# A change to a kernel

A Trainium2 kernel in raw Bass. Each change is traced through the code before it is run; then its result is given, and at the end why.

## The inputs

From the reference program:

~~~python
D_MODEL = 1024
BATCH = 1
SEQ = 1024
DEPTH = 1
N_MIXERS = 2
EPS = 1e-6
ATT_Q_HEADS = 16
ATT_KV_HEADS = 4
ATT_GROUP = ATT_Q_HEADS // ATT_KV_HEADS
ATT_HEAD_DIM = 64
WINDOW = 128
ATT_BLOCK = 128
REL_BUCKETS = 32
REL_MAX_DIST = 128
RET_HEADS = 4
RET_QK_DIM = D_MODEL // RET_HEADS
RET_V_DIM = 2 * RET_QK_DIM
RET_CHUNK = 128
ROPE_BASE = 10000.0
FFN_HIDDEN = -(-8 * D_MODEL // (3 * 256)) * 256
CHUNK = 64
N_MOD = 6
M_HEADS = 4
M_QK_DIM = 128
M_V_DIM = 256
M_QK_WIDTH = M_HEADS * M_QK_DIM
M_V_WIDTH = M_HEADS * M_V_DIM
CONV_WIDTH = 4
A_HEADS = 8
Q_LORA = 384
KV_LORA = 256
QK_NOPE = 128
QK_ROPE = 64
V_HEAD = 128
A_V_WIDTH = A_HEADS * V_HEAD
ROPE_THETA = 10000.0
Q_BLOCK = 128
N_BRANCHES = 2
IN_SIZES = (M_QK_WIDTH, M_QK_WIDTH, M_V_WIDTH, M_V_WIDTH, M_HEADS, M_HEADS,
            Q_LORA, KV_LORA, QK_ROPE, N_BRANCHES * D_MODEL)
D_IN = sum(IN_SIZES)
IN_SPLIT_POINTS = tuple(sum(IN_SIZES[:i + 1]) for i in range(len(IN_SIZES) - 1))
N_GROUPS = 4
def setup_inputs(seed=0):
    out = dict(first_inputs(seed))
    for name, value in second_inputs(seed + 1).items():
        if name != "x":
            out[name + "_2"] = value
    return out
def setup_inputs(seed=0):
    import zlib
    import numpy as np
    out = dict(_drawn_inputs(seed))
    spreads = {}
    factors = {'att_sink': 64.0,
     'mix_norm_pre': 3.931,
     'mix_norm_post': 2.864,
     'ffn_norm_pre': 2.675,
     'ffn_norm_post': 3.423,
     'mod_b_2': 3.458,
     'norm1_g_2': 8.0,
     'conv_b_2': 8.0,
     'igate_b_2': 64.0,
     'fgate_b_2': 7.545,
     'q_norm_g_2': 8.0,
     'kv_norm_g_2': 8.0,
     'w_uq_2': 3.751,
     'norm2_g_2': 5.39,
     'b_group_2': 7.762,
     'b_router_2': 8.0,
     'final_norm_g_2': 7.517}
    for name, (base, spread) in spreads.items():
        noise = np.random.default_rng([zlib.crc32(name.encode()), seed]).standard_normal(out[name].shape)
        drawn = base * np.exp(spread * noise) if base else spread * noise
        out[name] = __import__('jax').numpy.asarray(drawn.astype(out[name].dtype))
    for name, factor in factors.items():
        out[name] = (out[name] * factor).astype(out[name].dtype)
    return out
~~~

## The kernel

This version passes the check below. Parts that the changes do not touch are left out, as marked.

~~~python
from contextlib import ExitStack
import numpy as np
import concourse.bass as bass
from concourse import mybir
F32 = mybir.dt.float32
F32R = mybir.dt.float32r
I32 = mybir.dt.int32
U32 = mybir.dt.uint32
ACT = mybir.ActivationFunctionType
ALU = mybir.AluOpType
AX = mybir.AxisListType
P = 128
D = 1024
KD = D // P
S = 1024
# ... lines 16 to 23 left out
A_AT = X_AT + 32 * KIB
B_AT = A_AT + 64 * KIB
# ... lines 26 to 30 left out
class Chip:
    def __init__(self, nc, ctx):
        self.nc, self.sems = nc, []
        self.psum = ctx.enter_context(nc.psum_tensor("psum", [P, 8, HALF], F32))
        at = C_AT
        self.ones = self.place("ones", [P, P], F32, at)
        self.ident = self.place("ident", [P, P], F32, at + 512)
# ... lines 38 to 41 left out
        self.eps = self.place("eps", [P, 1], F32, at + 2176)
        self.x = self.place("x_res", [P, KD, S], F32, X_AT)
    def place(self, name, shape, dt, at):
        return self.nc.alloc_sbuf_tensor_at(name, shape, dt, offset=at)
    def sem(self, name):
# ... lines 47 to 52 stand in the diff
        self.nc.all_engine_barrier()
    def weights(self, name, kw, raw_at=None):
        at = W_AT if raw_at else W_AT + 8 * kw
        raw = self.place(name + "_w_raw", [P, 2, kw], F32, raw_at or W_AT)
# ... lines 57 to 62 stand in the diff
        self.chip, self.w_dram, self.cond_at, self.mod_at, self.COLS, self.slots = chip, w_dram, cond_at, mod_at, cols, slots
        if slots == 2:
            self.w = [chip.place(f"{name}_w{u}", [P, KD, cols], F32, at) for u, at in enumerate(places)]
        else:
            self.w = (chip.place(name + "_w0", [P, self.SPLIT, cols], F32, places[0]),
# ... lines 68 to 71 left out
    def on_sp(self, sp, j, u):
# ... lines 73 to 86 left out
    def on_dve(self, dve, j, u):
# ... lines 88 to 106 left out
    def turn(self, pe, t, slot):
        pe.wait_ge(self.summed, KD * t + KD + KD * self.slots)
        n = self.COLS // P
        for m in range(n):
            mm = pe.matmul(self.chip.psum[:, 4, ds(n * t + m)], self.acc[:, slot, m * P:(m + 1) * P], self.chip.ones[:, 0:1],
                           start=True, stop=True)
        mm.then_inc(self.turned, 1)
    def on_pe(self, pe, j, u):
# ... lines 115 to 128 left out
def rstd_steps(chip, name, width, n, bank, summed, out):
    nc = chip.nc
    root, done = (chip.sem(f"{name}_{s}") for s in ("root", "done"))
    sums = chip.psum[:, bank:bank + n // HALF, :].rearrange("p h t -> p (h t)")
    def on_dve(dve):
# ... lines 134 to 136 left out
    def on_act(act):
        act.wait_ge(summed, 1)
        nc.scalar.activation(out[:], sums, ACT.Sqrt, scale=1.0 / width, bias=chip.eps[:, 0:1]).then_inc(root, 1)
    return on_dve, on_act
def norm_modulate(chip, name, xs, n_k, n, load_x=None, update=None, gain=None, scale_col=None, shift_col=None,
                  hi=None, lo=None, store_x=None, whole=None, beside=None):
# ... lines 143 to 158 left out
    def full(k):
        return whole[:, k, :] if whole is not None else ring[k % 4][:]
# ... lines 161 to 167 left out
    def free_ring(engine, k):
        if whole is None and k >= 4:
            engine.wait_ge(q["hi"], k - 3)
            engine.wait_ge(q["lo"], k - 3)
    with nc.Block() as block:
        @block.sync
        def _(sp):
            if beside:
                beside[0](sp)
            if load_x is not None:
                for u in range(4):
                    sp.dma_start(xs[:, 2 * u:2 * u + 2, :], load_x[:, 2 * u:2 * u + 2, :]).then_inc(x_in[u], 16)
            if store_x is not None:
# ... lines 181 to 183 left out
        def _(pe):
            if update:
                for h in range(nh):
                    mm = nc.tensor.matmul(chip.psum[:, 2 + h, :], chip.ones[:], y_acc[:, h * HALF:(h + 1) * HALF], start=True, stop=True)
                mm.then_inc(y_summed, 1)
            if gain is None:
                return
            if beside:
                beside[1](pe)
            for i in range(pairs):
# ... lines 194 to 197 left out
                for h in range(nh):
                    mm = nc.tensor.matmul(chip.psum[:, h, :], chip.ones[:], ring[2 * i % 4][:, h * HALF:(h + 1) * HALF],
# ... lines 200 to 202 left out
        def _(act):
            if update:
                act1(act)
            if gain is None:
                return
            for k in range(n_k):
                if load_x is not None:
# ... lines 210 to 218 left out
            for k in range(n_k):
                if k % 2 == 0:
                    act.wait_ge(q["t"], k + 1)
                    free_ring(act, k)
                    if scale_col is not None:
# ... lines 224 to 227 left out
                if whole is None:
# ... lines 229 to 231 left out
        def _(dve):
            if gain is not None:
                if scale_col is not None:
# ... lines 235 to 256 left out
            if gain is None:
# ... lines 258 to 262 left out
            if beside:
                beside[2](dve)
            dve2(dve)
            dve.wait_ge(q["coef"], 1)
            for k in range(n_k + 2):
                if k < n_k:
# ... lines 269 to 272 left out
                    if k % 2 == 1:
                        dve.wait_ge(q["t"], n_t)
                        free_ring(dve, k)
                        if scale_col is not None:
                            nc.vector.tensor_scalar(full(k), tt[k % 4][:], coef[:, k:k + 1],
                                                    chip.mod[:, shift_col + k:shift_col + k + 1], ALU.mult, ALU.add).then_inc(q["full_d"], 1)
                        else:
                            nc.vector.tensor_scalar(full(k), tt[k % 4][:], coef[:, k:k + 1], None, ALU.mult).then_inc(q["full_d"], 1)
# ... lines 281 to 287 stand in the diff
    n_kc = n_k // chunks
    w_raw, w_hi, w_lo = chip.weights(name, n_kc * P, raw_at)
    w_in = [chip.sem(f"{name}_w_in{u}") for u in range(2)]
    hi_made, lo_made, used = chip.sem(name + "_w_hi_made"), chip.sem(name + "_w_lo_made"), chip.sem(name + "_used")
    first_lo = chip.sem(name + "_first_lo")
    per = 2 * chunks
    own_first = halves is not None and halves.splits and halves.pair
# ... lines 295 to 297 left out
    tail = chunks * (n_m - 2 * (n_pairs - 1))
    def pairs(engine, body, unroll=False):
        if unroll:
# ... lines 301 to 306 left out
    def tiles(engine, j, steps, work):
        for u in range(steps // chunks):
            work(engine, j, u, sums(u), used, chunks * (2 * j + u + 1) + 2)
    with nc.Block() as block:
        @block.sync
        def _(sp):
# ... lines 313 to 316 left out
            def body(j, is_last, steps):
                for v in range(steps):
# ... lines 319 to 322 left out
                    if on_sp and v % chunks == chunks - 1:
                        on_sp(sp, j, v // chunks)
            pairs(sp, body)
            if "sp" in end:
                end["sp"](sp)
        @block.scalar
        def _(act):
# ... lines 330 to 333 left out
            if halves and halves.splits:
                halves.on_act(act, lambda slot=0: split(slot, slot, 16))
            else:
                split(0, 0, 16)
                if halves:
                    halves.on_act(act)
            if "act" in start:
                start["act"](act)
            def body(j, is_last, steps):
                for v in range(steps):
                    if not (is_last and v == steps - 1) and not (own_first and isinstance(j, int) and j == 0 and v == 0):
                        split((v + 1) % 2, per * j + v + 1, 16 * (chunks * j + (v + 1) // 2 + 1))
                    if on_act and v % chunks == chunks - 1:
                        u = v // chunks
                        on_act(act, j, u, sums(u), used, chunks * (2 * j + u + 1) + 2)
            pairs(act, body, unroll)
            if "act" in end:
                end["act"](act)
        @block.gpsimd
        def _(pool):
            if "pool" in start:
                start["pool"](pool)
            def body(j, is_last, steps, first=False):
                for v in range(steps):
# ... lines 358 to 364 left out
                    if on_pool and v % chunks == chunks - 1:
                        u = v // chunks
                        on_pool(pool, j, u, sums(u), used, chunks * (2 * j + u + 1) + 2)
# ... lines 368 to 371 left out
            if "pool" in end:
                end["pool"](pool)
        @block.vector
        def _(dve):
# ... lines 376 to 378 left out
            if halves and halves.splits:
                halves.on_dve(dve, split_first)
            else:
                split_first()
                if halves:
                    halves.on_dve(dve)
            if "dve" in start:
                start["dve"](dve)
            if on_dve:
                pairs(dve, lambda j, is_last, steps: tiles(dve, j, steps, on_dve), unroll)
            if "dve" in end:
                end["dve"](dve)
# ... lines 391 to 396 stand in the diff
                for v in range(steps):
                    u, c = v // chunks, v % chunks
                    pe.wait_ge(lo_made, per * j + v + 3)
                    if c == 0:
                        banks_read(pe, j, u)
                    for k in range(n_kc):
                        for p3, (w, a) in enumerate(((w_hi, hi), (w_hi, lo), (w_lo, hi))):
                            if first:
                                halves.on_pe(pe, u, k, p3)
                            for h in range(nh):
                                mm = nc.tensor.matmul(chip.psum[:, 2 * u + h, :], w[:, v % 2, k * P:(k + 1) * P],
                                                      (a[u] if isinstance(a, tuple) else a)[:, c * n_kc + k, h * HALF:(h + 1) * HALF],
                                                      start=(c == 0 and k == 0 and p3 == 0),
                                                      stop=(c == chunks - 1 and k == n_kc - 1 and p3 == 2))
                    mm.then_inc(used, 1)
                    if on_pe and c == chunks - 1:
                        on_pe(pe, j, u)
            if own_first:
                halves.first_pair(pe, w_hi, w_lo, hi, lo, lo_made, used)
                for j in range(1, n_pairs):
                    body(j, j == n_pairs - 1, tail if j == n_pairs - 1 else per)
            elif halves:
# ... lines 419 to 422 left out
            else:
                pairs(pe, body, unroll)
            if "pe" in end:
                end["pe"](pe)
def tile_of(t, i):
    return t[:, ds(i), :].rearrange("p m t -> p (m t)")
def project(chip, name, w_dram, n_k, hi, lo, n, y, acc, post_gain, gate_col, chunks=1, raw_at=None, load_x=None, beside=None, halves=None,
            spill=None, other=None):
# ... lines 431 to 435 left out
    def start_sp(sp):
        if beside:
            beside.start_sp(sp)
    def start_pe(pe):
        if beside:
            beside.start_pe(pe)
    def end_dve(dve):
# ... lines 443 to 445 left out
        if beside:
            beside.end_dve(nc.vector)
    def end_pe(pe):
        if beside:
            beside.end_pe(pe)
    y_ring = [chip.place(f"{name}_y{u}", [P, n], F32, FREE_AT + (7 + 4 * u) * KIB) for u in range(2)] if spill is not None else None
    y_sent = [chip.sem(f"{name}_y_sent{u}") for u in range(2)]
    def end_act(act):
        if spill is not None:
            for u in range(2):
                act.wait_ge(y_sent[u], 16 * KD // 2)
    def on_pe(pe, j, u):
        if beside:
            beside.on_pe(pe, j, u)
        if other:
            other.on_pe(pe, 2 * j + u)
    def end_sp(sp):
        if load_x is not None:
            sp.dma_start(chip.x[:], load_x).then_inc(x_in, 16)
            sp.wait_ge(x_in, 16)
    def start_act(act):
        act.sem_inc(copied, 2)
        if gate_col is not None:
            act.wait_ge(coef_made, 1)
    def on_act(act, j, u, sums, used, done):
# ... lines 471 to 473 left out
        if gate_col is None:
            nc.scalar.copy(tile_of(y, 2 * j + u), sums).then_inc(copied, 1)
        elif spill is None:
# ... lines 477 to 483 left out
        if other:
            other.on_act(act, 2 * j + u)
    def start_dve(dve):
        if gate_col is not None:
# ... lines 488 to 490 left out
    def on_dve(dve, j, u, sums, used, done):
        if beside:
            beside.on_dve(nc.vector, j, u)
        dve.wait_ge(squared, 2 * j + u + 1)
        dve.wait_ge(added, 2 * j + u + 1)
        nc.vector.tensor_tensor(acc[:], acc[:], sq[1 - u][:], ALU.add).then_inc(added, 1)
        if other:
            other.on_dve(dve, 2 * j + u)
    gemm(chip, name, w_dram, KD, n_k, hi, lo, n, lambda pe, j, u: pe.wait_ge(copied, 2 * j + u + 1),
# ... lines 500 to 506 stand in the diff
    def __init__(self, chip, y, y_acc, gate_col, post_gain, gain, scale_col, shift_col, hi, lo):
        self.chip, self.y, self.y_acc, self.gate_col, self.post_gain = chip, y, y_acc, gate_col, post_gain
        self.gain, self.scale_col, self.shift_col, self.hi, self.lo = gain, scale_col, shift_col, hi, lo
        self.rstd_y = chip.place("fn_rstd_y", [P, 2, HALF], F32, FREE_AT + 4 * KIB)
        self.rstd = chip.place("fn_rstd", [P, HALF], F32, FREE_AT + 8 * KIB)
# ... lines 512 to 520 left out
        return self.chip.x[:, k, half * HALF:(half + 1) * HALF]
    def start_pe(self, pe):
        chip = self.chip
        for h in range(2):
            pe.matmul(chip.psum[:, 4 + h, :], chip.ones[:], self.y_acc[:, h * HALF:(h + 1) * HALF], start=True, stop=True)\
                .then_inc(self.y_summed, 1)
# ... lines 527 to 532 stand in the diff
            act.wait_ge(self.y_summed, h + 1)
            act.activation(self.rstd_y[:, h, :], chip.psum[:, 4 + h, :], ACT.Sqrt, scale=1.0 / D, bias=chip.eps[:, 0:1]).then_inc(self.y_root, 1)
        split_first()
        for k in range(KD):
            act.wait_ge(self.x_new, k + 1)
            if k >= 2:
# ... lines 539 to 563 left out
    def on_dve(self, dve, split_first):
# ... lines 565 to 590 left out
    def on_pe(self, pe, slot, k, part):
        if slot == 0 and part < 2:
            pe.wait_ge((self.hi_made, self.lo_made)[part], k + 1)
class SecondNorm:
    def __init__(self, chip, gain, scale_col, shift_col, out):
        self.chip, self.gain, self.scale_col, self.shift_col, self.out = chip, gain, scale_col, shift_col, out
# ... lines 597 to 602 left out
    def on_act(self, act, m):
# ... lines 604 to 609 left out
    def on_dve(self, dve, m):
# ... lines 611 to 632 left out
    def on_pe(self, pe, m):
        if m == 4:
            pe.wait_ge(self.added, 7)
            self.chip.nc.tensor.matmul(self.chip.psum[:, 5, :], self.chip.ones[:], self.out[:, 0, :], start=True, stop=True)\
                .then_inc(self.summed, 1)
class FirstUpdate:
    AT = 2
    def __init__(self, chip, acc, y_dram):
        self.chip, self.acc, self.y_dram = chip, acc, y_dram
        self.ring = [chip.place(f"fu_y{u}", [P, HALF], F32, FREE_AT + (5 + 4 * u) * KIB) for u in range(2)]
        self.t = chip.place("fu_t", [P, HALF], F32, FREE_AT + 7 * KIB)
        self.rstd = chip.place("fu_rstd", [P, HALF], F32, FREE_AT + 11 * KIB)
        self.summed, self.root, self.inverted, self.t_made, self.x_new = \
            (chip.sem("fu_" + s) for s in ("summed", "root", "inverted", "t_made", "x_new"))
# ... lines 647 to 652 stand in the diff
    def on_act(self, act, j):
        k = j - self.AT
        if 0 <= k < KD:
            if k >= 2:
                act.wait_ge(self.t_made, k - 1)
            act.dma_start(self.ring[k % 2][:], self.y_dram[k, :, :]).then_inc(self.y_in[k % 2], 16)
    def on_dve(self, dve, j):
# ... lines 660 to 672 left out
class NormInPlace:
    def __init__(self, chip, gain, scale_col, shift_col, x_dram):
        self.chip, self.gain, self.scale_col, self.shift_col, self.x_dram = chip, gain, scale_col, shift_col, x_dram
# ... lines 676 to 683 left out
    def on_act(self, act, m):
# ... lines 685 to 694 left out
    def on_dve(self, dve, m):
# ... lines 696 to 719 left out
    def on_pe(self, pe, m):
        if m == 4:
            pe.wait_ge(self.added, 7)
            self.chip.nc.tensor.matmul(self.chip.psum[:, 5, :], self.chip.ones[:], self.acc[:], start=True, stop=True)\
                .then_inc(self.summed, 1)
class LastNorm:
# ... lines 726 to 729 left out
        self.chip, self.y, self.y_acc, self.gain, self.scale_col, self.shift_col = chip, y, y_acc, gain, scale_col, shift_col
# ... lines 731 to 745 left out
    def first_pair(self, pe, w_hi, w_lo, hi, lo, w_lo_made, used):
        chip, mm_ = self.chip, self.chip.nc.tensor.matmul
        def products(u, k, h, start, stop, waits=None):
            for p3, (w, a) in enumerate(((w_hi, hi), (w_hi, lo), (w_lo, hi))):
                if waits is not None and p3 < 2:
# ... lines 751 to 754 left out
        def early(steps):
            for n in steps:
                pe.wait_ge(self.early_hi, n + 1)
                pe.wait_ge(self.early_lo, n + 1)
                for u in range(2):
# ... lines 760 to 765 stand in the diff
            mm_(chip.psum[:, 5, :], chip.ones[:], self.sq[k % 4][:], start=(k == 0), stop=(k == KD - 1)).then_inc(self.used, 1)
        early(range(2, KD))
        for u in range(2):
            for k in range(KD):
                mm = products(u, k, 1, k == 0, k == KD - 1, (self.hi_made, self.lo_made))
            mm.then_inc(used, 1)
    def on_act(self, act, split):
        chip = self.chip
# ... lines 774 to 801 left out
    def on_dve(self, dve, split_first):
        chip, v = self.chip, self.chip.nc.vector
# ... lines 804 to 838 left out
def ffn(chip, w_in_dram, w_out_dram, mod_w_dram, att_y, att_acc, y_dram, x_dram):
# ... lines 840 to 842 left out
    for half in range(2):
# ... lines 844 to 865 left out
        def on_act(act, j, u, sums, used, done):
# ... lines 867 to 870 left out
            elif half == 1:
                update.on_act(act, j)
# ... lines 873 to 877 left out
        def on_dve(dve, j, u, sums, used, done):
# ... lines 879 to 888 left out
            elif half == 1:
                update.on_dve(dve, j)
        gemm(chip, nm + "i", w_in_dram, 2 * KF, KD, h_hi, h_lo, HALF,
             lambda pe, j, u: pe.wait_ge((silu_made, gated_made)[u], j + 1),
             on_act=on_act, on_dve=on_dve, start={"act": start_act, "dve": start_dve, "pe": start_pe}, halves=first, unroll=half == 1)
        later = LaterModulation(chip, nm + "m", mod_w_dram[8 * half:8 * half + 8, :, :], KD, (6 + 3 * half) * KD,
                                (B_AT + 56 * KIB, A_AT + 27 * KIB))
        if half == 0:
            project(chip, "ff0o", w_out_dram, KF, g_hi, g_lo, HALF, None, acc0, chip.gains[:, 3, :], 40, chunks=2,
                    raw_at=A_AT + 16 * KIB, beside=later, spill=y_dram, other=SecondNorm(chip, chip.gains[:, 2, :], 32, 24, whole))
    acc1 = chip.place("ff1_yacc", [P, HALF], F32, FREE_AT + 14 * KIB)
    y = chip.place("ff1_y", [P, KD, HALF], F32, A_AT)
    project(chip, "ff1o", w_out_dram, KF, g_hi, g_lo, HALF, y, acc1, chip.gains[:, 3, :], 40, chunks=2, raw_at=A_AT + 16 * KIB,
            beside=later, other=NormInPlace(chip, chip.gains[:, 4, :], 56, 48, x_dram))
# ... lines 903 to 907 left out
def token_major(chip, pe, a_hi, a_lo, w_hi, w_lo, n_k, width, before, summed, bank=0):
    nc = chip.nc
    for n in range(NB):
        before(n)
        for k in range(n_k):
            for p3, (a, w) in enumerate(((a_hi, w_hi), (a_hi, w_lo), (a_lo, w_hi))):
                mm = nc.tensor.matmul(chip.psum[:, bank + n % 2, 0:width], a[:, k, n * P:(n + 1) * P],
# ... lines 915 to 937 left out
def opening(chip, A, h_hi, h_lo, v, bias, bias_table_dram, weights):
# ... lines 939 to 968 left out
    with nc.Block() as block:
# ... lines 970 to 998 left out
        def _(pool):
            nc.gpsimd.memset(chip.ones[:], 1.0).then_inc(q["made"], 1)
            nc.gpsimd.memset(chip.eps[:], EPS).then_inc(q["made"], 1)
            nc.gpsimd.memset(chip.ident[:], 0.0).then_inc(q["zeroed"], 1)
            pool.wait_ge(q["zeroed"], 1)
            nc.gpsimd.affine_select(out=chip.ident[:], in_=chip.ident[:], compare_op=ALU.not_equal,
# ... lines 1005 to 1011 left out
        def _(pe):
            pe.wait_ge(q["made"], 3)
            for i in range(KD // 2):
                pe.wait_ge(q["paired"], i + 1)
                for n in range(2):
                    mm = nc.tensor.matmul(chip.psum[:, n, :], chip.ones[:], half(ring[2 * i % 4], n),
# ... lines 1018 to 1025 left out
                for n in range(2):
                    mm = nc.tensor.matmul(chip.psum[0:1, 2 + n, :], chip.act_c[:, k:k + 1], half(w_sc[:, k, :], n),
                                          start=(k == 0), stop=(k == KD - 1))
            mm.then_inc(q["sc_rows"], 1)
            pe.wait_ge(q["sc_row"], 1)
            for m in range(KD):
# ... lines 1032 to 1042 stand in the diff
            for k in range(KD):
                pe.wait_ge(q["hi"], k + 1)
                pe.wait_ge(q["lo"], k + 1)
                for n in range(NB):
                    for p3, (a, w) in enumerate(((h_hi, v_hi), (h_hi, v_lo), (h_lo, v_hi))):
# ... lines 1048 to 1136 left out
def band_attention(chip, weights, sink_dram, h_hi, h_lo, bias, v, y):
# ... lines 1138 to 1164 left out
    with nc.Block() as block:
# ... lines 1166 to 1254 left out
        def _(pe):
# ... lines 1256 to 1262 left out
                                                  start=(k == 0 and p3 == 0), stop=(k == KD - 1 and p3 == 2))
                mm.then_inc(projected, 1)
            def body(g, more):
                pe.wait_ge(scaled, NU * g + 2)
                project_tile(g, 1)
# ... lines 1268 to 1273 stand in the diff
                        if p < 2:
                            pe.wait_ge(qk_ready, 3 * g + 2 + m)
                        pe.wait_ge(logits, NU * g + 2 * p + 2)
                        for i in range(2):
# ... lines 1278 to 1283 stand in the diff
                        i, nk = t % HPG, band(t // HPG)[1]
                        pe.wait_ge(probs, NU * g + t + 2)
                        pe.wait_ge(pt_made, NU * g + t + 1)
                        for c in range(nk):
                            mm = nc.tensor.transpose(chip.psum[:, 6 + t % 2, c * P:(c + 1) * P],
                                                     pr[:, i, 1 + c * P:1 + (c + 1) * P], chip.ident[:])
# ... lines 1290 to 1304 left out
                    if n >= 0 and p % 2 == 0:
                        pe.wait_ge(scaled, NU * g + HPG * n + HPG + 2)
                        pe.wait_ge(y_written, NB * g + n + 1)
                        for c in range(2):
                            mm = nc.tensor.transpose(chip.psum[:, 2 + n % 2, c * P:(c + 1) * P],
                                                     o_tm[:, n % 2, c * P:(c + 1) * P], chip.ident[:])
# ... lines 1311 to 1315 left out
class Halves:
    splits = False
    def __init__(self, chip, name, y, hi, lo, n_k, slot=0):
        self.nc, self.y, self.hi, self.lo, self.n_k, self.slot = chip.nc, y, hi, lo, n_k, slot
        self.hi_made, self.lo_made = chip.sem(name + "_hi_made"), chip.sem(name + "_lo_made")
    def on_act(self, act):
        for k in range(self.n_k):
            self.nc.scalar.copy(self.hi[:, k, :], self.y[:, k, :]).then_inc(self.hi_made, 1)
    def on_dve(self, dve):
# ... lines 1325 to 1328 left out
    def on_pe(self, pe, slot, k, part):
# ... lines 1330 to 1334 left out
def latents(chip, A, h_hi, h_lo, lat, ckv_hi, ckv_lo, key_hi, key_lo, table, sums, weights, halves):
    nc = chip.nc
    KEY, GATES, CQ = KV_K, KV_K + 1, KV_K + 2
    raw_at = B_AT + 40 * KIB
# ... lines 1339 to 1351 left out
    def on_act(act, j, u, sums, used, done):
# ... lines 1353 to 1367 left out
    def on_dve(dve, j, u, sums, used, done):
# ... lines 1369 to 1400 left out
    def on_pe(pe, j, u):
        m = 2 * j + u
        if m == KEY:
            pe.wait_ge(q["paired"], 1)
            for h in range(2):
                mm = nc.tensor.matmul(chip.psum[:, 4 + h, :], chip.ones[:], sq[0][:, h * HALF:(h + 1) * HALF], start=True, stop=True)
# ... lines 1407 to 1412 left out
    gemm(chip, "lat", A["w_lat"], N_LAT, KD, h_hi, h_lo, S, lambda pe, j, u: pe.wait_ge(q["copied"], 2 * j + u + 1),
         on_act=on_act, on_dve=on_dve, on_pe=on_pe, start={"act": start_act},
         raw_at=raw_at, halves=halves, unroll=True)
# ... lines 1416 to 1441 left out
def latent_attention(chip, weights, cq_raw, cq_sums, cq, ckv, table, key, y):
# ... lines 1443 to 1472 left out
    with nc.Block() as block:
# ... lines 1474 to 1609 left out
        def _(pe):
# ... lines 1611 to 1624 left out
            def turn_o(h, b):
                pe.wait_ge(scaled, NB * h + b + 3)
                pe.wait_ge(y_written, NB * h + b + 2)
                nc.tensor.transpose(chip.psum[:, 7, (b % 2) * P:(b % 2 + 1) * P], o_tm[:, b % 2, :],
                                    chip.ident[:]).then_inc(o_turned, 1)
            def body(h, first, more):
                for u in range(NB + 4):
# ... lines 1632 to 1647 left out
                    if 0 <= t < NB:
# ... lines 1649 to 1652 left out
                        for c in range(t + 1):
                            mm = nc.tensor.transpose(chip.psum[:, 4 + c // 4, (c % 4) * P:(c % 4 + 1) * P],
                                                     pr[:, t % 2, c * P:(c + 1) * P], chip.ident[:])
# ... lines 1656 to 1677 left out
            for i in range(2 * NB):
# ... lines 1679 to 1687 left out
                if i == 1:
                    for part in range(2):
                        for n in range(2):
                            mm = nc.tensor.matmul(chip.psum[:, 4 + n, :], chip.ones[:], cq_sums[part][:, n * HALF:(n + 1) * HALF],
# ... lines 1692 to 1701 left out
class GateRows:
    ONE, LI, F, T, B, G, M = range(7)
    def __init__(self, chip, gates, bias_dram, rows_dram, g_cols):
        self.chip, self.gates, self.bias_dram, self.rows_dram, self.g_cols = chip, gates, bias_dram, rows_dram, g_cols
# ... lines 1706 to 1714 left out
    def on_act(self, act, j, u):
# ... lines 1716 to 1737 left out
    def on_dve(self, dve, j, u):
# ... lines 1739 to 1757 left out
    def end_pe(self, pe):
        n = XH * NB
        pe.wait_ge(self.g_in, 16)
        pe.transpose(self.chip.psum[:, 7, 0:n], self.g_blocks[:], self.chip.ident[0:n, 0:n]).then_inc(self.g_turned, 1)
# ... lines 1762 to 1764 left out
def mlstm(chip, w_dram, wv_dram, conv_dram, rows_dram, g_cols, h_hi, h_lo, y, sums_dram):
# ... lines 1766 to 1810 left out
    with nc.Block() as block:
# ... lines 1812 to 1916 left out
        def _(dve):
# ... lines 1918 to 1948 left out
            with dve.Fori(0, XH) as h:
# ... lines 1950 to 1976 left out
                        nc.vector.tensor_tensor(wsum[:, c, t0:t0 + w], wsum[:, c, t0:t0 + w], wt[:, u % 2, 0:w],
                                                ALU.add).then_inc(s_["added"], 1)
                    if 4 <= u < 4 + len(FINISH):
                        FINISH[u - 4](h, 0)
                for finish in FINISH:
# ... lines 1982 to 1987 stand in the diff
                    for k in range(KD):
                        for p3, (w, a) in enumerate(((w_hi, h_hi), (w_hi, h_lo), (w_lo, h_hi))):
                            for s in range(2):
                                mm = nc.tensor.matmul(chip.psum[:, 2 * (m % 2) + s, :], w[:, m % 2, k * P:(k + 1) * P],
                                                      a[:, k, s * HALF:(s + 1) * HALF],
# ... lines 1993 to 1999 left out
                token_major(chip, pe, h_hi, h_lo, v_hi, v_lo, KD, VW,
                            lambda n: pe.wait_ge(s_["v_ready"], NB * h + n - 1) if n >= 2 else None, s_["v_summed"], bank=4)
# ... lines 2002 to 2007 left out
                for u in range(NU + 1):
# ... lines 2009 to 2015 left out
                    if u >= 1:
# ... lines 2017 to 2020 left out
                        for i in range(XV):
                            mm = nc.tensor.matmul(chip.psum[:, 2 + 3 * c + i, t0:t0 + w], v[:, j, i * P:(i + 1) * P],
                                                  wt[:, x % 2, 0:w], start=(j == 0), stop=(j == 4 * c + 3))
                        mm.then_inc(s_["applied"], 1)
                        if j == 4 * c + 3:
# ... lines 2026 to 2031 stand in the diff
    mix = chip.place(name + "_mix", [P, 2, S], F32, FREE_AT + 4 * KIB)
    part = chip.place(name + "_part", [P, S], F32, FREE_AT + 12 * KIB)
    th_made, mixed, part_in, stored, added = (chip.sem(f"{name}_{x}") for x in ("th_made", "mixed", "part_in", "stored", "added"))
    def on_act(act, j, u, sums, used, done):
        if u == 0:
# ... lines 2037 to 2046 left out
        if beside:
            beside.on_act(act, j, u)
    def on_dve(dve, j, u, sums, used, done):
# ... lines 2050 to 2061 left out
        if beside:
            beside.on_dve(dve, j, u)
    def end_dve(dve):
        if beside:
            beside.end_dve(dve)
    def end_pe(pe):
        if beside:
            beside.end_pe(nc.tensor)
    def start_dve(dve):
        if beside:
            beside.start_dve(nc.vector)
# ... lines 2073 to 2077 left out
    def start_sp(sp):
        if beside:
            beside.start_sp(sp)
        if not last:
            sp.sem_inc(stored, 16)
    def end_sp(sp):
        if not last:
            sp.wait_ge(stored, 16 * (KD + 1))
# ... lines 2086 to 2092 stand in the diff
    acc = chip.place("go_acc", [P, S], F32, FREE_AT + 4 * KIB)
    sq = [chip.place(f"go_sq{u}", [P, S], F32, FREE_AT + (8 + 4 * u) * KIB) for u in range(2)]
    halved, added, squared, summed = (chip.sem("go_" + x) for x in ("halved", "added", "squared", "summed"))
    x_in = [chip.sem(f"go_x_in{u}") for u in range(2)]
    def start_sp(sp):
        for u in range(2):
            sp.sem_inc(x_in[u], 16)
    def on_sp(sp, j, u):
        m = 2 * j + u
        sp.wait_ge(halves.lo_made, m + 1)
# ... lines 2103 to 2106 left out
    def on_act(act, j, u, sums, used, done):
# ... lines 2108 to 2116 left out
    def on_dve(dve, j, u, sums, used, done):
        dve.wait_ge(used, done)
        dve.wait_ge(x_in[u], 16 * j + 32)
        nc.vector.scalar_tensor_tensor(tile_of(chip.x, 2 * j + u), sums, coef[:, ds(2 * j + u)], tile_of(chip.x, 2 * j + u),
                                       ALU.mult, ALU.add).then_inc(added, 1)
        dve.wait_ge(squared, 2 * j + u + 1)
# ... lines 2123 to 2129 stand in the diff
N_MORE = (TOPK * S - NE) // P
N_BLK = NE + N_MORE
N_OUT = G + NE
FAR = 1000.0
def norm_route(chip, gain, scale_col, shift_col, wr_dram, br_dram, h, h_tm_dram, x_tm, slot_w, more_rows, token_ids,
# ... lines 2135 to 2153 left out
    both = chip.place("ro_both", [P, TOPK, NB, NE], F32, FREE_AT + 9 * KIB)
# ... lines 2155 to 2182 left out
    with nc.Block() as block:
# ... lines 2184 to 2225 left out
        def _(pe):
            def turn(t):
# ... lines 2228 to 2230 left out
                for k in range(KD):
                    mm = nc.tensor.transpose(chip.psum[:, 4 + 2 * (t % 2) + k // 4, (k % 4) * P:(k % 4 + 1) * P],
                                             src[:, k, i * P:(i + 1) * P], chip.ident[:])
                mm.then_inc(q["turned"], 1)
            for n in range(2):
                nc.tensor.matmul(chip.psum[:, n, :], chip.ones[:], half(squares[0], n), start=True, stop=False)
                nc.tensor.matmul(chip.psum[:, n, :], chip.ones[:], half(squares[1], n), start=False, stop=True)\
                    .then_inc(q["summed"], 1)
            pe.wait_ge(q["diag_made"], 1)
            for n in range(2):
                mm = nc.tensor.matmul(chip.psum[:, 2 + n, :], chip.ones[:], diag[:, 4 * n:4 * n + 4, :].rearrange("p k t -> p (k t)"),
# ... lines 2242 to 2254 left out
            for i in range(NB):
                mm = nc.tensor.transpose(chip.psum[:, 0, i * N_OUT:(i + 1) * N_OUT], lgt[:, i * P:(i + 1) * P],
                                         chip.ident[0:N_OUT, 0:N_OUT])
# ... lines 2258 to 2265 left out
            nc.tensor.matmul(chip.psum[:, 1, 0:NB * NE], chip.ones[:], o32[:, 3, :, :].rearrange("p t e -> p (t e)"),
                             start=False, stop=True)
            nc.tensor.matmul(chip.psum[:, 2, 0:NE], chip.ones[:], csum[:, :, NB - 1], start=True, stop=True)\
# ... lines 2269 to 2279 left out
        def _(act):
# ... lines 2281 to 2291 left out
            nc.scalar.activation(warm[:], chip.ones[:, 0:1], ACT.Sqrt)
# ... lines 2293 to 2316 left out
        def _(dve):
# ... lines 2318 to 2324 left out
            v.tensor_tensor(diag, chip.ident[:].rearrange("p (o t) -> p o t", o=1).broadcast_to([P, KD, P]),
# ... lines 2326 to 2368 left out
            v.tensor_tensor(o32[:, 3, :, :], csum[:].rearrange("p e t -> p t e"), m, ALU.subtract).then_inc(q["before"], 1)
# ... lines 2370 to 2380 left out
            link(v.tensor_tensor_scan(c32[:, 2, :], chip.ones[:, 0:NE], c32[:, 0, :], 0.0,
# ... lines 2382 to 2428 left out
        for _ in range(2):
# ... lines 2430 to 2468 left out
def experts_programs(chip, raw, xg, h_tm_dram, sums_dram, more_rows, token_ids, slot_w, weights, in_blk, of_blk, combine):
# ... lines 2470 to 2505 left out
    def on_sp(sp, route):
# ... lines 2507 to 2515 left out
        combine.on_sp(sp)
    def on_pool(pool):
# ... lines 2518 to 2538 left out
                raw.load_more_d(nc.gpsimd, i + 2, more_rows[:, n:n + 1])
            if i >= 1:
                store(i - 1)
        store(LAST)
        pool.wait_ge(stored[0], 16 * ((N_BLK + 1) // 2))
        pool.wait_ge(stored[1], 16 * (N_BLK // 2))
# ... lines 2545 to 2550 stand in the diff
                pe.wait_ge(q["x_lo_made"], i)
            for k in range(KD):
                mm = nc.tensor.transpose(chip.psum[:, 2 + k // 4, (k % 4) * P:(k % 4 + 1) * P], xg[i % 3][:, k * P:(k + 1) * P],
                                         chip.ident[:])
            mm.then_inc(q["x_turned"], 1)
# ... lines 2556 to 2582 left out
        def turn_a(i):
            pe.wait_ge(q["a_made"], i + 1)
            for n in range(DC):
                mm = nc.tensor.transpose(psum_a(i)[:, n * P:(n + 1) * P], a_tm[:, n * P:(n + 1) * P], chip.ident[:])
# ... lines 2587 to 2602 left out
    def on_act(act):
# ... lines 2604 to 2656 left out
        combine.on_act(act)
    def on_dve(dve, t_stored):
# ... lines 2659 to 2707 left out
        combine.on_dve(dve)
    return {"sp": on_sp, "pool": on_pool, "pe": on_pe, "act": on_act, "dve": on_dve}
class Combine:
    def __init__(self, chip, x_tm, gate_r, sums_dram, final_dram, out_dram):
        self.chip, self.x_tm, self.gate_r, self.sums_dram, self.final_dram, self.out_dram = \
# ... lines 2713 to 2726 left out
    def on_sp(self, sp):
# ... lines 2728 to 2735 left out
    def on_act(self, act):
        nc, st = self.chip.nc, self.st
        nc.scalar.activation(self.warm[:], self.chip.ones[:, 0:1], ACT.Sqrt)
# ... lines 2739 to 2746 left out
    def on_dve(self, dve):
# ... lines 2748 to 2772 left out
def two_blocks(nc, A):
    with ExitStack() as ctx:
        chip = Chip(nc, ctx)
# ... lines 2776 to 2778 left out
        part = nc.dram_tensor("merged_part", [KD, P, S], F32).ap()
        decay_rows = nc.dram_tensor("decay_rows", [3, XH, S], F32).ap()
        h_tm = nc.dram_tensor("h_token_major", [S, D], F32).ap()
        sums = nc.dram_tensor("expert_sums", [S, D], F32).ap()
# ... lines 2783 to 2796 left out
        project(chip, "wo", A["wo"], KD, att_s[0], att_s[1], S, y, y_acc, None, None, load_x=x_view,
                beside=LaterModulation(chip, "wom", A["mod_w1"], 0, 2 * KD, (A_AT, A_AT + 16 * KIB), cols=512, slots=2),
                halves=Halves(chip, "band_s", att, att_s[0], att_s[1], KD))
# ... lines 2800 to 2818 left out
        merge(chip, "ga", A["w_merge_a"], h, branch_s, None, part, last=False,
              halves=Halves(chip, "la_s", branch, branch_s[0], branch_s[1], KD, slot=1),
              beside=GateRows(chip, lat[:, 0, :], A["gate_bias"], decay_rows, g_cols))
        mlstm(chip, A["w_ml"], A["w_mlv"], A["conv"], decay_rows, g_cols, h[0], h[1], branch, sums)
        merged = chip.place("merged", [P, KD, S], F32, X_AT)
        merge(chip, "gm", A["w_merge_m"], h, branch_s, merged, part, last=True,
              halves=Halves(chip, "ml_s", branch, branch_s[0], branch_s[1], KD, slot=1))
        merged_s = pair("merged_s", A_AT)
        squares = gated_output(chip, A["w_out"], merged_s[0], merged_s[1], 64, x_mid,
                     halves=Halves(chip, "me_s", merged, merged_s[0], merged_s[1], KD))
# ... lines 2829 to 2845 left out
def layouts(I):
    def feature_tiles(w, chunks=1):
        n_k, n_m = w.shape[0] // P // chunks, w.shape[1] // P
        return w.reshape(chunks, n_k, P, n_m, P).transpose(3, 0, 2, 1, 4).reshape(n_m * chunks, P, n_k * P)
# ... lines 2850 to 2894 left out
    return {
# ... lines 2896 to 2904 left out
        "wo": feature_tiles(I["att_w_o"][0]),
# ... lines 2906 to 2933 left out
~~~

## The check

Each version is built for the chip and then run in the instruction-level simulator with its race detector on. The run must end, and the outputs must be finite and agree with the reference within bounds. A version can fail by a data race, a semaphore race, a deadlock, NaN or inf, wrong values, a read of memory that it has not written, or a refusal by the build. The simulator fills memory that was never written with NaN and refuses most reads of bytes that still belong to an earlier tile.

## Change 1, to the kernel above

~~~diff
--- before.py
+++ after.py
@@ -47,6 +47,9 @@
         s = self.nc.alloc_semaphore(name=name)
         self.sems.append(s)
         return s
+    def keep_busy(self, n, bank=7):
+        for _ in range(n):
+            self.nc.tensor.matmul(self.psum[:, bank, 0:P], self.ident[:], self.ones[:], start=True, stop=True)
     def renew_semaphores(self):
         self.nc.clear_and_free_semaphores(self.sems)
         self.sems = []
@@ -57,6 +60,7 @@
         hi = self.place(name + "_w_hi", [P, 2, kw], F32R, at)
         lo = self.place(name + "_w_lo", [P, 2, kw], F32R, at + 8 * kw)
         return raw, hi, lo
+BUSY = {"wo": 22, "ga": 20, "gm": 22, "go": 24, "ml": 38, "ml_end": 32}
 class LaterModulation:
     TILES, SPLIT = 8, 5
     def __init__(self, chip, name, w_dram, cond_at, mod_at, places, cols=384, slots=1):
@@ -281,7 +285,7 @@
                 if whole is None and 2 <= k and k - 2 < n_k:
                     make_lo(nc.vector, k - 2)
 def gemm(chip, name, w_dram, n_m, n_k, hi, lo, n, banks_read, on_act=None, on_dve=None, on_pool=None,
-         on_sp=None, on_pe=None, start=None, end=None, chunks=1, raw_at=None, halves=None, unroll=False):
+         on_sp=None, on_pe=None, start=None, end=None, chunks=1, raw_at=None, halves=None, unroll=False, busy=0):
     nc = chip.nc
     start, end = start or {}, end or {}
     nh = n // HALF
@@ -391,6 +395,7 @@
         @block.tensor
         def _(pe):
             pe.sem_inc(used, 2)
+            chip.keep_busy(busy)
             if "pe" in start:
                 start["pe"](pe)
             def body(j, is_last, steps, first=False):
@@ -500,7 +505,7 @@
          on_act=on_act, on_dve=on_dve, on_sp=beside and beside.on_sp, on_pe=on_pe,
          start={"act": start_act, "dve": start_dve, "sp": start_sp, "pe": start_pe},
          end={"sp": end_sp, "dve": end_dve, "pe": end_pe, "act": end_act},
-         chunks=chunks, raw_at=raw_at, halves=halves, unroll=other is not None)
+         chunks=chunks, raw_at=raw_at, halves=halves, busy=BUSY.get(name, 0), unroll=other is not None)
 class FirstNorm:
     splits = True
     pair = False
@@ -527,6 +532,7 @@
         for k in range(KD):
             pe.wait_ge(self.squared, k + 1)
             pe.matmul(chip.psum[:, 6, :], chip.ones[:], self.sq[k % 2][:], start=(k == 0), stop=(k == KD - 1)).then_inc(self.used, 1)
+        chip.keep_busy(28)
     def on_act(self, act, split_first):
         chip = self.chip
         for h in range(2):
@@ -647,6 +653,7 @@
         self.y_in = [chip.sem(f"fu_y_in{u}") for u in range(2)]
     def start_pe(self, pe):
         self.chip.nc.tensor.matmul(self.chip.psum[:, 4, :], self.chip.ones[:], self.acc[:], start=True, stop=True).then_inc(self.summed, 1)
+        self.chip.keep_busy(14)
     def start_act(self, act):
         act.wait_ge(self.summed, 1)
         act.activation(self.rstd[:], self.chip.psum[:, 4, :], ACT.Sqrt, scale=1.0 / D, bias=self.chip.eps[:, 0:1]).then_inc(self.root, 1)
@@ -760,6 +767,7 @@
                     pe.wait_ge(w_lo_made, u + 3)
                     products(u, self.FIRST[n], 0, n == 0, n == KD - 1)
         mm_(chip.psum[:, 4, :], chip.ones[:], self.y_acc[:], start=True, stop=True).then_inc(self.y_summed, 1)
+        chip.keep_busy(20)
         early(range(0, 2))
         for k in range(KD):
             pe.wait_ge(self.squared, k + 1)
@@ -1032,11 +1040,13 @@
                 mm = nc.tensor.matmul(chip.psum[:, 5, SC + m:SC + m + 1], sc_row[0:1, m * P:(m + 1) * P], chip.ones[0:1, 0:1],
                                       start=True, stop=True)
             mm.then_inc(q["sc_turned"], 1)
+            chip.keep_busy(54)
             pe.wait_ge(q["sh_summed"], KD)
             for m in range(KD):
                 mm = nc.tensor.matmul(chip.psum[:, 6, SH + m:SH + m + 1], acc[:, m * P:(m + 1) * P], chip.ones[:, 0:1],
                                       start=True, stop=True)
             mm.then_inc(q["sh_turned"], 1)
+            chip.keep_busy(16)
             pe.wait_ge(q["v_lo"], 1)
             pe.wait_ge(q["tabled"], 1)
             pe.wait_ge(q["mod"], 2)
@@ -1268,6 +1278,8 @@
                 pe.wait_ge(y_written, NB * g + 2)
                 project_tile(g, 2)
                 for p in range(NP + 3):
+                    if p == 0:
+                        chip.keep_busy(6)
                     if p < NP:
                         n, m = divmod(p, 2)
                         b0, nk, _ = band(n)
@@ -1278,6 +1290,8 @@
                             rows = slice(i * DH, (i + 1) * DH)
                             nc.tensor.matmul(chip.psum[:, 4 + i, 0:nk * P], q[rows, m, n * P:(n + 1) * P],
                                              kd[rows, b0 * P:(b0 + nk) * P], start=True, stop=True).then_inc(scored, 1)
+                    if p == 0:
+                        chip.keep_busy(5)
                     for t in (2 * p - 2, 2 * p - 1):
                         if not 0 <= t < NU:
                             continue
@@ -1982,6 +1996,7 @@
                     finish(h, 1)
         @block.tensor
         def _(pe):
+            chip.keep_busy(BUSY["ml"])
             with pe.Fori(0, XH) as h:
                 def project_tile(m):
                     pe.wait_ge(s_["lo_made"], NT * h + m + 2)
@@ -2026,6 +2041,7 @@
                             pe.wait_ge(s_["added"], NU * h + x + 1)
                             nc.tensor.matmul(chip.psum[:, 2 + 3 * c + XV, :], chip.ones[:], wsum[:, c, :],
                                              start=True, stop=True).then_inc(s_["totalled"], 1)
+            chip.keep_busy(BUSY["ml_end"], bank=0)
 def merge(chip, name, w_dram, h, branch, out, part_dram, last, halves, beside=None):
     nc = chip.nc
     th = chip.place(name + "_th", [P, S], F32, FREE_AT)
@@ -2086,7 +2102,7 @@
     gemm(chip, name, w_dram, 2 * KD, KD, (h[0], branch[0]), (h[1], branch[1]), S,
          lambda pe, j, u: pe.wait_ge((th_made, mixed)[u], j + 1), on_act=on_act, on_dve=on_dve,
          start={"act": start_act, "dve": start_dve, "sp": start_sp}, end={"sp": end_sp, "dve": end_dve, "pe": end_pe},
-         halves=halves, unroll=beside is not None)
+         halves=halves, busy=BUSY.get(name, 0), unroll=beside is not None)
 def gated_output(chip, w_dram, hi, lo, gate_col, load_x, halves):
     nc = chip.nc
     coef = chip.place("go_coef", [P, KD], F32, FREE_AT)
@@ -2123,7 +2139,7 @@
         dve.wait_ge(summed, 2 * j + u + 1)
         nc.vector.tensor_tensor(acc[:], acc[:], sq[1 - u][:], ALU.add).then_inc(summed, 1)
     gemm(chip, "go", w_dram, KD, KD, hi, lo, S, lambda pe, j, u: pe.wait_ge(added, 2 * j + u + 1),
-         on_act=on_act, on_dve=on_dve, on_sp=on_sp, start={"act": start_act, "dve": start_dve, "sp": start_sp}, halves=halves)
+         on_act=on_act, on_dve=on_dve, on_sp=on_sp, start={"act": start_act, "dve": start_dve, "sp": start_sp}, halves=halves, busy=BUSY["go"])
     return acc, sq[1]
 G, EPG, TOPK, DE = 4, 8, 2, 256
 NE = G * EPG
@@ -2545,6 +2561,7 @@
         pool.sem_inc(combine.ready, 1)
     def on_pe(pe, route):
         pe.wait_ge(route["copied"], 2 * NB)
+        chip.keep_busy(44)
         def turn_x(i):
             pe.wait_ge(x_in[i % 3], 16 * (i // 3 + 1))
             if i >= 1:
~~~

### Trace

1. The hunks in order.
- `Chip.keep_busy(n, bank=7)`: n fp32 matmuls, `ident` against `ones`, into `psum[:, bank, 0:P]`. No wait, no increment.
- `BUSY`: counts for "wo", "ga", "gm", "go", "ml", "ml_end".
- `gemm(..., busy=0)`: burst into bank 7 after `pe.sem_inc(used, 2)`, before `start["pe"]`. `project`, `merge` and `gated_output` pass counts.
- `FirstNorm.start_pe`: 28 after the bank 6 sums. `FirstUpdate.start_pe`: 14 after the bank 4 sum. `LastNorm.first_pair`: 20 after the bank 4 sum.
- `opening`: 54 after `sc_turned`, 16 after `sh_turned`.
- `band_attention`: at p == 0, 6 before the score matmuls and 5 after.
- `mlstm`: 38 before the head loop; 32 into bank 0 after it.
- experts `on_pe`: 44 after the `copied` wait.

2. Are the operands legal? `ones` and `ident` are both placed as `[P, P], F32`. Stationary is 128 by 128, moving is 128 by 128, output 128 columns: 512 bytes of a 2 KiB bank. Both operands start at partition 0. TensorE reads SBUF and writes fp32 PSUM. Both operands have the same dtype. `start=True, stop=True` is what the other single matmuls use. Nothing reads the result, and identity times ones is finite.

3. Are `ones` and `ident` written before the earliest read? `opening` is where Pool makes them. The memsets of `ones` and `eps` each increment `made`; `ident` is zeroed, then finished by `affine_select` after `zeroed`. PE begins with `pe.wait_ge(q["made"], 3)`. The two printed increments give 2; the third can only be met by the remaining Pool work. The increment on `affine_select` itself is in left-out lines. Later programs use `ident` for transposes throughout, so it stays live.

4. Does the burst disturb an open accumulation? By the Trainium skill's PSUM page, a starting matmul clears the written-bits of its whole bank in the quadrants it writes, not of other banks. So only groups open in bank 7 (or 0 for `ml_end`) matter. TensorE's own writes land in issue order, so for these 128-row bursts a later starting matmul into the same bank is safe. The real hazard is another engine reading bank 7 (or 0) with no order.

5. `gemm` proper. Products go to `psum[:, 2 * u + h, :]`, u in 0..1, h in 0..1: banks 0 to 3. "wo": `LaterModulation.turn` uses bank 4. "ga": `GateRows.end_pe` transposes into bank 7 and its reader must follow `g_turned`; the burst is first on PE and the transpose last, so the transpose overwrites it before any read. "gm" and "go": no printed bank 7 user. A reader from the previous block? The burst has no wait above it on that block's readers (`used` and `copied` are fresh), so it lives on the block boundary; the printed lines do not show the boundary's barrier itself. For other names `BUSY.get(name, 0)` gives `range(0)`, nothing issued.

6. `FirstNorm.start_pe`: y sums in 4 and 5, squares k = 0..7 in bank 6 with start at 0 and stop at 7. The 28 come after k = 7 and go to bank 7. `FirstUpdate`: bank 4 carries `summed`; ACT reads bank 4 while PE is in bank 7, different banks. `NormInPlace` and `SecondNorm` use bank 5. Disjoint.

7. `first_pair`: early products are in banks 0 and 2, later 1 and 3, y sum in 4, squares in 5. The burst is issued between the y sum and `early(range(0, 2))`. Do the half-0 groups, if already open, lose bits? They are in other banks, so no.

8. `opening`. Banks printed: 0 and 1 for sums, 2 and 3 for rows, 5 for SC columns, 6 for SH columns. After `sc_turned` an engine may read bank 5 while PE writes 7; after `sh_turned` bank 6 likewise. One question stays: `pe.wait_ge(q["tabled"], 1)` comes after both bursts and before the V products. If the bias table had been formed in bank 7, its reader would be unordered with the burst. The printed banks leave 4 and 7 as candidates; the matmul that makes it, if it exists, is in left-out lines. No printed line places it in 7. The V products that follow begin their own groups on the same queue after the 16.

9. `band_attention`, where bank 7 is truly used: `psum[:, 6 + t % 2, ...]` takes odd t. Within one g, p = 0 gives t = -2 and -1, both skipped, so both bursts precede the first transpose into 7, at p = 1, t = 1. What about the previous g's last odd t, NU - 1, and its reader? Before the loop, PE passed `pe.wait_ge(scaled, NU * g + 2)`. Other waits on `scaled` show the same offset of 2: for n it asks `NU * g + HPG * n + HPG + 2`. So at g = 1 all NU outputs of g = 0 are scaled. An output is scaled only after its value product, which needs the transposed probabilities copied out of banks 6 and 7. The bank 7 read is therefore finished, by the waits that guard each step of this chain of data dependences. For g = 0 nothing of this block has written it.

10. The projections in the same block: could tile 0 of g sit in 6 and 7, still unread at p == 0? Tile 1 waits `scaled` and tile 2 waits `y_written`, the latter guarding the banks 2 and 3 of the output transposes. Tile 0's bank expression is left out; 4 and 5, reused by the scores after `qk_ready`, is consistent with the printed waits. Not settled by printed lines. The second burst, of 5, has the score matmuls in 4 and 5 ahead of it; readers of those are in other banks.

11. `mlstm`, start: 38 into bank 7 before any work. The head's first use of 7 is `2 + 3 * c + XV`, with c = 1 and two value tiles: 7, a starting matmul later on the queue. `GateRows`' bank 7 result from "ga" was read in the earlier block.

12. `mlstm`, end: at this point the finishers may still read banks 5 to 7 of the last head, so bank 7 would be a conflict; the call says `bank=0`. Bank 0 holds projections (`2 * (m % 2) + s`) and possibly scores. The last applied unit needs `wt`, made from its scores, so score readers are finished when PE passes that point, if the left-out score banks are 0 and 1. V sums are at 4 and 5.

13. Experts: `norm_route` turns into `4 + 2 * (t % 2) + k // 4`, so 6 and 7 for odd t. The burst stands behind `pe.wait_ge(route["copied"], 2 * NB)`, 16. Two sources of eight blocks make 16 turns, so 16 copies cover the last odd t. The expert transposes then use 2 and 3 and `psum_a`; its first bank 7 writer, if any, is later on PE.

14. Semaphores and deadlock: no increment or wait was added or moved, so no count changes and no cycle can form. The additions only delay PE. Python scope: `BUSY` is module-level, `chip` is in scope at every call, `self.keep_busy` is reached through `self.chip` in `FirstUpdate`.

15. Weighing: every printed bank 7 reader is ordered before or after the bursts. The riskiest new access is the p == 0 burst in `band_attention`, closed by `pe.wait_ge(scaled, NU * g + 2)`. The remaining risk is a left-out bank 7 reader in `opening` or tile 0 of the band projection, which would appear as a data race. The forecast is a pass.

Verdict before the run: it passes the check (chance of passing: 80 in 100).

### Result

The version passed the check. It also gave the right result on a Trainium2 chip.

## Why change 1 passed

A near version failed with a data race:

~~~text
PsumBankConflict: PSUM bank conflict (core 0): Activation READ(psum) and the earlier PE WRITE(psum) both use PSUM bank 7, partitions 0-31, and nothing orders them: the earlier instruction is PE instruction #11232 and engine Activation is only synchronized with PE instructions through #11215.
Prior Instruction I-14299 :  PE Matmult out=[dt.float32@psum_set+3584:[[4096, 128], [1, 128]]] in=[dt.float32@ones_49_set:[[128, 128], [1, 128]], dt.float32@ident_50_set:[[128, 128], [1, 128]]] start_tensor_calc=True stop_tensor_calc=True tile_size=(128, 128) tile_position=(0, 0) 
[cut]
~~~

From that version to this one:

~~~diff
--- before.py
+++ after.py
@@ -2561,6 +2561,6 @@
         pool.sem_inc(combine.ready, 1)
     def on_pe(pe, route):
-        chip.keep_busy(48)
         pe.wait_ge(route["copied"], 2 * NB)
+        chip.keep_busy(44)
         def turn_x(i):
             pe.wait_ge(x_in[i % 3], 16 * (i // 3 + 1))
~~~

The place most easily broken is the burst in the experts' `on_pe`. `keep_busy` defaults to bank 7 and has no wait of its own. In `norm_route` the turns write `psum[:, 4 + 2 * (t % 2) + k // 4, ...]`, so an odd `t` fills banks 6 and 7, and another engine must copy them out. Here the burst stands behind `pe.wait_ge(route["copied"], 2 * NB)`, that is 16 copies, so those reads are over before the first burst matmul.

The near version put `chip.keep_busy(48)` above that wait. The simulator then found an Activation read of bank 7 against a PE write at `psum_set+3584`, and 3584 = 7 * 512. Activation was synchronized with PE only through #11215, while the write is #11232. The write's operands are `ones` and `ident`, as in `keep_busy`. The read is likely the copy of an odd turn; the message does not name that instruction.

The deciding rule comes from the message and the Trainium skill's PSUM page: two engines may not use one bank and quadrant unordered, even when nobody wants the written value. The count also fell from 48 to 44, but a count orders nothing; the moved line does. The passing result on the chip was reported for this version only; no chip result is given for the near version.

The trace in hindsight. The forecast was right. Step 13 decided it: it named banks 6 and 7 for odd turns and the `copied` wait of 16. Step 15 ranked the `band_attention` burst as the riskiest access, while the near version broke at the experts' burst.

Step 3's "can only be met by the remaining Pool work" was a guess, since lines of other engines in `opening` are left out too. Steps 5, 8, 10 and 12 leaned on unprinted lines: the block boundary, the bank of the bias table, the bank of tile 0 and the score banks. The simulator pass settles that none of these raised a conflict there; it does not show which unseen line orders them. Step 13's sixteen turns were inferred from `2 * NB`.

To carry over. When filler matmuls with an unused result are added, treat each as a real write to its PSUM bank: see that no accumulation is open there, find the last earlier read or write of that bank on each other engine, check that a wait or a block boundary covering it stands above the burst, and check that any later access there by another engine is ordered after the burst.
